# A change to a kernel

A Trainium2 kernel in Tile for eight cores. Each change is traced through the code before it is run; then its result is given, and at the end why.

## The inputs

From the reference program:

~~~python
D_MODEL = 1024
BATCH = 1
SEQ = 1024
DEPTH = 1
EPS = 1e-6
SSD_EXPAND = 2
SSD_D_INNER = SSD_EXPAND * D_MODEL
SSD_HEAD_DIM = 64
SSD_N_HEADS = SSD_D_INNER // SSD_HEAD_DIM
SSD_N_GROUPS = 4
SSD_D_STATE = 128
SSD_GN = SSD_N_GROUPS * SSD_D_STATE
SSD_CONV_DIM = SSD_D_INNER + 2 * SSD_GN
SSD_CONV_WIDTH = 5
SSD_CHUNK = 128
DT_MIN = 0.001
DT_MAX = 0.1
ATTN_N_HEADS = 16
ATTN_N_KV_HEADS = 4
ATTN_HEAD_DIM = 64
ATTN_Q_DIM = ATTN_N_HEADS * ATTN_HEAD_DIM
ATTN_KV_DIM = ATTN_N_KV_HEADS * ATTN_HEAD_DIM
ATTN_WINDOW = 128
ATTN_BLOCK = 128
D_FF = -(-8 * D_MODEL // (3 * 256)) * 256
IN_SIZES = (SSD_D_INNER, SSD_CONV_DIM, SSD_N_HEADS, SSD_N_HEADS,
            ATTN_Q_DIM, ATTN_KV_DIM, ATTN_KV_DIM, D_MODEL, D_MODEL)
IN_PROJ_DIM = sum(IN_SIZES)
kernel_name = 'hybrid_ssd_swa_gated_encoder'
_drawn_inputs = setup_float32
def setup_float32(seed: int = 0) -> dict:
    key = jax.random.key(0)
    ks = jax.random.split(key, 20)
    f32 = jnp.float32
    nrm = lambda k, shape, s: jax.random.normal(k, shape, f32) * s
    gain = lambda k, n: 1.0 + 0.05 * jax.random.normal(k, (DEPTH, n), f32)
    def dt_bias(k):
        u = jax.random.uniform(k, (DEPTH, SSD_N_HEADS), f32)
        dt = jnp.exp(u * (np.log(DT_MAX) - np.log(DT_MIN)) + np.log(DT_MIN))
        return dt + jnp.log(-jnp.expm1(-dt))
    def a_log(k):
        return jnp.log(jax.random.uniform(k, (DEPTH, SSD_N_HEADS), f32, 1.0, 16.0))
    return {
        'x': jax.random.normal(ks[0], (BATCH, SEQ, D_MODEL), f32),
        'pre_mix_norm': gain(ks[1], D_MODEL),
        'w_in': nrm(ks[2], (DEPTH, D_MODEL, IN_PROJ_DIM), D_MODEL ** -0.5),
        'conv_w': nrm(ks[3], (DEPTH, SSD_CONV_WIDTH, SSD_CONV_DIM), SSD_CONV_WIDTH ** -0.5),
        'conv_b': nrm(ks[4], (DEPTH, SSD_CONV_DIM), 0.02),
        'dt_bias_f': dt_bias(ks[5]),
        'dt_bias_b': dt_bias(ks[6]),
        'A_log_f': a_log(ks[7]),
        'A_log_b': a_log(ks[8]),
        'D_skip': 1.0 + 0.1 * jax.random.normal(ks[9], (DEPTH, SSD_N_HEADS), f32),
        'ssd_norm': gain(ks[10], SSD_D_INNER),
        'w_ssd_proj': nrm(ks[11], (DEPTH, SSD_D_INNER, D_MODEL), SSD_D_INNER ** -0.5),
        'attn_sink': nrm(ks[12], (DEPTH, ATTN_N_HEADS), 0.5),
        'w_attn_proj': nrm(ks[13], (DEPTH, ATTN_Q_DIM, D_MODEL), ATTN_Q_DIM ** -0.5),
        'w_out': nrm(ks[14], (DEPTH, D_MODEL, D_MODEL), D_MODEL ** -0.5),
        'post_mix_norm': gain(ks[15], D_MODEL),
        'pre_ffn_norm': gain(ks[16], D_MODEL),
        'w_ffn_in': nrm(ks[17], (DEPTH, D_MODEL, 2 * D_FF), D_MODEL ** -0.5),
        'w_ffn_out': nrm(ks[18], (DEPTH, D_FF, D_MODEL), D_FF ** -0.5),
        'post_ffn_norm': gain(ks[19], D_MODEL),
    }
def setup_float32(seed=0):
    import zlib
    import numpy as np
    out = dict(_drawn_inputs(seed))
    spreads = {}
    factors = {'attn_sink': 5.284}
    for name, (base, spread) in spreads.items():
        noise = np.random.default_rng([zlib.crc32(name.encode()), seed]).standard_normal(out[name].shape)
        drawn = base * np.exp(spread * noise) if base else spread * noise
        out[name] = __import__('jax').numpy.asarray(drawn.astype(out[name].dtype))
    for name, factor in factors.items():
        out[name] = (out[name] * factor).astype(out[name].dtype)
    return out
def setup_inputs():
    return {k: jnp.asarray(v).astype(jnp.bfloat16) for k, v in setup_float32(0).items()}
~~~

## The kernel

This version passes the check below. Lines that stand in the diff are not repeated here, as marked.

~~~python
import math
import concourse.bass as bass
import concourse.tile as tile
from concourse import mybir
from concourse.kernels.custom_comms.operand import DstId, remote_transfer
from concourse.libnrt import PhysicalAddress, get_dma_mask_from_physical, logical_to_physical_core_id
BF = mybir.dt.bfloat16
F32 = mybir.dt.float32
ACT = mybir.ActivationFunctionType
ALU = mybir.AluOpType
GR = [list(range(8))]
EPS = 1e-6
NF = 22
MESH = ("core_a", "core_b", "hbm")
def input_shard_spec():
    return {
        "x": (None, MESH, None),
        "dt_bias_f": (None, MESH),
        "dt_bias_b": (None, MESH),
        "A_log_f": (None, MESH),
        "A_log_b": (None, MESH),
        "D_skip": (None, MESH),
        "attn_sink": (None, MESH),
    }
def kernel(tc, ins, outs):
    nc = tc.nc
    out = outs[0][0]
    pe, dve, act, pool, sp = nc.tensor, nc.vector, nc.scalar, nc.gpsimd, nc.sync
    w_in = ins["w_in"][0]
    from contextlib import ExitStack
    es = ExitStack()
    P = es.enter_context(tc.tile_pool(name="persist", bufs=1))
    PS = es.enter_context(tc.tile_pool(name="ps", bufs=1, space=bass.MemoryType.PSUM))
    NB = {"mm": 2, "ssd": 3, "att": 3}
    def bank(tag="mm", dt=F32):
        return PS.tile([128, 512] if dt == F32 else [128, 1024], dt, name=tag, tag=tag, bufs=NB[tag])
    def T(p, shape, dt, name, **kw):
        return p.tile(shape, dt, name=name, **kw)
    def v4(a):
        return a.rearrange("p (a b) -> p a b", a=4)
    xo = T(P, [128, 1024], BF, "xo")
    sp.dma_start(out=xo[:], in_=ins["x"][0])
    NW = 13
    W = es.enter_context(tc.tile_pool(name="w", bufs=NW))
    def wtile(name):
# ... lines 46 to 73 stand in the diff
    ones = T(P, [128, 128], BF, "ones")
    U = T(A, [128, 2, 128], BF, "U")
    S2 = T(A, [128, 2, 128], BF, "S2")
    dve.memset(ones[:], 1.0)
    def sel(o, cm, step, op, base=0):
        pool.affine_select(out=o, in_=ones[:], pattern=[[step, 128]], compare_op=op, fill=0.0, base=base, channel_multiplier=cm)
    sel(ident[:], 1, -1, ALU.is_equal)
    mhalf = T(P, [128, 1], F32, "mhalf")
    dve.memset(mhalf[:], -0.5)
    def rsq(dst, s0, s1, eps, pl):
        ms = T(pl, [128, 1], F32, "ms", bufs=2)
        dve.tensor_scalar(ms[:], s0, s1, eps, ALU.add, ALU.add)
        pool.tensor_tensor(dst, ms[:], mhalf[:], ALU.pow)
    ss0 = T(B, [128, 2], F32, "ss0")
    junk = T(B, [128, 1024], BF, "junk", tag="junk")
    act.activation(junk[:, 0:512], xo[:, 0:512], ACT.Square, accum_out=ss0[:, 0:1])
    dve.tensor_tensor_reduce(out=junk[:, 512:1024], in0=xo[:, 512:1024], in1=xo[:, 512:1024], scale=1.0, scalar=0.0,
                             op0=ALU.mult, op1=ALU.add, accum_out=ss0[:, 1:2])
    r0 = T(B, [128, 1], F32, "r0")
    rsq(r0[:], ss0[:, 0:1], ss0[:, 1:2], 1024 * EPS, B)
    vps = bank("ssd", BF)
    pe.transpose(vps[:, 0:8], pm8[:], ident[0:8, 0:8])
    pmT = T(B, [128, 8], F32, "pmT")
    dve.tensor_copy(pmT[:], vps[:, 0:8])
    dg = T(B, [128, 128], BF, "dg")
    dve.tensor_scalar(dg[:], ident[:], r0[:], 32.0, ALU.mult, ALU.mult)
    hTo = T(B, [128, 2, 512], BF, "hTo")
    dist = T(B, [128, 384], F32, "dist")
    hi_ = T(B, [128, 16], mybir.dt.int32, "hi_")
    hf = T(B, [128, 16], F32, "hf")
    slo = T(B, [128, 16], F32, "slo")
    slm = T(B, [128, 2], F32, "slm")
    hTs = [W.tile([128, 8, 2, 128], BF, name=f"hT{q}", tag="wc") for q in range(4)]
    for hh in range(2):
        p = bank("att")
        for d in range(4):
            pe.matmul(p[:, d * 128:(d + 1) * 128], lhsT=xo[:, (hh * 4 + d) * 128:(hh * 4 + d + 1) * 128], rhs=dg[:], start=True, stop=True)
        for q in range(2):
            k0 = hh * 4 + q * 2
            dve.tensor_tensor(hTo[:, hh, q * 256:(q + 1) * 256].rearrange("p (a b) -> p a b", a=2), p[:, q * 256:(q + 1) * 256].rearrange("p (a b) -> p a b", a=2),
                              pmT[:, k0:k0 + 2].unsqueeze(2).to_broadcast([128, 2, 128]), ALU.mult)
    with tc.collective(replica_groups=GR, shared_outs=[t[:] for t in hTs], sems=4) as cc:
        incs = []
        for hh in range(4):
            incs.append(cc.remote_dma_broadcast_einops(hTs[hh][:].rearrange("p r k l -> p r (k l)"), hTo[:, hh // 2, (hh % 2) * 256:(hh % 2) * 256 + 256], remote_sem=cc.sems[hh], repeat="R p f -> S p R f"))
        for hh in range(4):
            cc.wait_inc(cc.sems[hh], incs[hh], acquire=[hTs[hh][:]])
    def hT(k, r0_, nr):
        t = hTs[k // 2]
        return t[:, r0_, k % 2, :] if nr == 1 else t[:, r0_:r0_ + nr, k % 2, :]
    stream = []
    for nm, nk in (("w_attn_proj", 8), ("w_ssd_proj", 16), ("w_out", 8)):
        for i in range(nk // 2):
            stream.append((ins[nm][0][i * 256:(i + 1) * 256, :].rearrange("(k p) c -> p k c", p=128), 2))
    wfi = ins["w_ffn_in"][0]
    for j in range(11):
        for o in (0, 2816):
            stream.append((wfi[:, o + j * 256:o + (j + 1) * 256].rearrange("(k p) c -> p k c", p=128), 8))
    for i in range(11):
        stream.append((ins["w_ffn_out"][0][i * 256:(i + 1) * 256, :].rearrange("(k p) c -> p k c", p=128), 2))
    got = []
    def pull(p, n, eng=sp, hold=None):
        for _ in range(n):
            if len(got) == len(stream):
                return
            src, a = stream[len(got)]
            t = p.tile([128, 2048], BF, name="wc", tag="wc")
            v = t[:].rearrange("p (a b) -> p a b", a=a)
            if hold is not None:
                dve.tensor_copy(t[:, 0:1], hold)
                hold = None
            eng.dma_start(out=v, in_=src)
            got.append(v)
    wpm = T(P, [128, 1024], BF, "wpm")
    wpf = T(P, [128, 1024], BF, "wpf")
    wg, wz = wtile("wg"), wtile("wz")
    wdv = T(B, [128, 8, 72], BF, "wdv")
    dve.tensor_copy(wdv[:, 0, 0:1], hTo[:, 1, 511:512])
    gate = colload(wdv[:, :, 0:64], g * 64 + 6464, 64)
# ... lines 153 to 174 stand in the diff
    pool.iota(dist_i, pattern=[[-1, 384]], base=128, channel_multiplier=1)
    dve.tensor_copy(dist[:], dist_i)
    act.activation(dist[:], dist[:], ACT.Abs)
    pool.iota(hi_[:], pattern=[[1, 16]], base=1, channel_multiplier=0)
    dve.tensor_copy(hf[:], hi_[:])
    act.activation(slo[:], hf[:], ACT.Exp, scale=-0.5 * math.log(2.0))
    dve.tensor_copy(slm[:], slo[:, bass.ds(pidv * 2, 2)])
    bias = T(A, [128, 2, 384], F32, "bias")
    for h in range(2):
        dve.tensor_scalar(bias[:, h, :], dist[:], slm[:, h:h + 1], None, ALU.mult)
        pool.affine_select(out=bias[:, h, :], in_=bias[:, h, :], pattern=[[1, 384]], compare_op=ALU.is_ge, fill=1e30, base=0, channel_multiplier=-1)
        pool.affine_select(out=bias[:, h, :], in_=bias[:, h, :], pattern=[[-1, 384]], compare_op=ALU.is_ge, fill=1e30, base=256, channel_multiplier=1)
    scf = T(P, [128, 22], F32, "scf")
    dve.tensor_copy(scf[:], sc[:])
    nsk = T(P, [128, 2], F32, "nsk")
    dve.tensor_scalar(nsk[:], sc[:, 20:22], -1.0, None, ALU.mult)
# ... lines 191 to 205 stand in the diff
    def pmm(p, w, c0, n, k):
        pe.matmul(v4(p[:]), lhsT=w[:, k, c0:c0 + 128], rhs=hT(k, n * 4, 4), start=(k == 0), stop=(k == 7))
    def proj(w, c0, n, evac, tag="mm"):
        p = bank(tag)
        for k in range(8):
            pmm(p, w, c0, n, k)
        evac(n, p)
# ... lines 213 to 225 stand in the diff
        for c4 in range(4):
            c = q4 * 4 + c4
            for k in range(8):
                pe.matmul(p[:, c4 * 128:c4 * 128 + 72], lhsT=hT(k, c, 1), rhs=wdv[:, k, :], start=(k == 0), stop=(k == 7))
        pv = v4(p[:])
# ... lines 231 to 237 stand in the diff
    act.activation(ax[:], ax[:], ACT.Exp, scale=-1.0)
    act.activation(ax[:], ax[:], ACT.Ln, bias=1.0)
    dve.tensor_scalar(dt[:], dtr2, 0.0, None, ALU.max)
    dve.tensor_tensor(dt[:], dt[:], ax[:], ALU.add)
    af = T(A, [128, 8, 8], F32, "af")
    abf = T(A, [128, 8, 8], BF, "abf")
    dt3 = dt[:].rearrange("p (c a) -> p c a", a=8)
    dt4 = dt[:].rearrange("p (c d h) -> p c d h", d=2, h=4)
    dve.tensor_tensor(af[:], dt3, An[:].unsqueeze(1).to_broadcast([128, 8, 8]), ALU.mult)
    dve.tensor_copy(abf[:], af[:])
    cps = bank("ssd")
    ab2 = abf[:].rearrange("p a b -> p (a b)")
    pe.matmul(cps[:, 0:64], lhsT=S2[:, 0, :], rhs=ab2, start=True, stop=True)
    pe.matmul(cps[:, 64:128], lhsT=S2[:, 1, :], rhs=ab2, start=True, stop=True)
    pe.matmul(cps[:, 128:192], lhsT=ones[:], rhs=ab2, start=True, stop=True)
    ecu = T(A, [128, 3, 8, 2, 4], F32, "ecu")
    act.activation(ecu[:].rearrange("p a b c d -> p (a b c d)"), cps[:, 0:192], ACT.Exp)
    wst = T(A, [128, 8, 2, 4], F32, "wst")
    for d in range(2):
        dve.scalar_tensor_tensor(out=wst[:, :, d, :], in0=dt4[:, :, d, :], scalar=0.25, in1=ecu[:, d, :, d, :], op0=ALU.mult, op1=ALU.mult)
    decS = T(A, [128, 6, 2, 4], F32, "decS")
# ... lines 259 to 292 stand in the diff
        act.copy(kpad[64:128, 1, n * 512:(n + 1) * 512], p[64:128, :])
# ... lines 294 to 301 stand in the diff
            dve.tensor_scalar(au[:, 0, h, :], U[:, 0, :], af[:, c, h:h + 1], None, ALU.mult)
        pool.tensor_tensor(au[:, 1, :, :], U[:, 1, :].unsqueeze(1).to_broadcast([128, 4, 128]),
                           abf[:, c, 4:8].unsqueeze(2).to_broadcast([128, 4, 128]), ALU.mult)
        abc = T(A, [128, 2, 4, 64], BF, "abc", bufs=2)
        pool.tensor_copy(abc[:], abf[:, c, :].rearrange("p (d h) -> p d h", d=2).unsqueeze(3).to_broadcast([128, 2, 4, 64]))
        sg = bank("ssd")
        for d in range(2):
            pe.matmul(sg[:], lhsT=S2[:, d, :], rhs=au[:, d, :, :].rearrange("p a b -> p (a b)"), start=(d == 0), stop=(d == 1))
        act.activation(Eall[:, c, :, :].rearrange("p a b -> p (a b)"), sg[:], ACT.Exp)
        eap = bank("ssd")
        for d in range(2):
            for t in range(2):
# ... lines 314 to 335 stand in the diff
        if Hd is not None:
            pe.matmul(R_[:], lhsT=ident[:], rhs=Hd[:], start=True, stop=False)
        for d, c in ((0, i), (1, 7 - i)):
            pe.matmul(R_[:, d * 256:(d + 1) * 256], lhsT=xbS[:, c, 256:384], rhs=xw[:, c, d, :, :].rearrange("p a b -> p (a b)"), start=(Hd is None), stop=(Hd is None or d == 1))
        if i < 6:
            Hd = T(A, [128, 512], BF, "Hd", bufs=2)
            dve.tensor_tensor(Hd[:].rearrange("p (a b) -> p a b", b=64), R_[:].rearrange("p (a b) -> p a b", b=64),
                              decS[:, i, :, :].rearrange("p a b -> p (a b)").unsqueeze(2).to_broadcast([128, 8, 64]), ALU.mult)
        act.copy(Hs[:, i, :], R_[:])
    asend = T(A, [128, 8, 3, 128], BF, "asend")
    for gq in range(2):
        rs = T(A, [128, 8], F32, "rs", bufs=2)
        pr = T(A, [128, 8, 384], BF, "pr", bufs=2)
        mn = T(A, [128, 8], F32, "mn", bufs=2)
        for b4 in range(4):
            b = gq * 4 + b4
            k0, k1 = max(0, b - 1), min(8, b + 2)
            nk = (k1 - k0) * 128
            bo = (k0 - b + 1) * 128
            for h in range(2):
                j = b4 * 2 + h
                p = bank("att")
                pe.matmul(p[:, 0:nk], lhsT=qT[:, b * 128:(b + 1) * 128], rhs=kpad[:, h, k0 * 128:k1 * 128], start=True, stop=True)
                s = T(A, [128, 384], F32, "s", bufs=3)
                dve.tensor_tensor_reduce(out=s[:, 0:nk], in0=p[:, 0:nk], in1=bias[:, h, bo:bo + nk], scale=1.0, scalar=nsk[:, h:h + 1],
                                         op0=ALU.add, op1=ALU.min, accum_out=mn[:, j:j + 1])
                act.activation(pr[:, j, 0:nk], s[:, 0:nk], ACT.Exp, bias=mn[:, j:j + 1], scale=-1.0, accum_out=rs[:, j:j + 1])
        sk = T(A, [128, 8], F32, "sk", bufs=2)
        dve.tensor_tensor(sk[:].rearrange("p (a b) -> p a b", b=2), mn[:].rearrange("p (a b) -> p a b", b=2),
                          scf[:, 20:22].unsqueeze(1).to_broadcast([128, 4, 2]), ALU.add)
        act.activation(sk[:], sk[:], ACT.Exp)
        dve.tensor_tensor(sk[:], sk[:], rs[:], ALU.add)
        dve.reciprocal(sk[:], sk[:])
        for b4 in range(4):
            b = gq * 4 + b4
            k0, k1 = max(0, b - 1), min(8, b + 2)
            nb = k1 - k0
            pTs = []
            for h in range(2):
                j = b4 * 2 + h
                dd = T(A, [128, 128], BF, "dd", bufs=2)
                dve.tensor_scalar(dd[:], ident[:], sk[:, j:j + 1], None, ALU.mult)
                tp = bank("att")
                for i in range(nb):
                    pe.matmul(tp[:, i * 128:(i + 1) * 128], lhsT=pr[:, j, i * 128:(i + 1) * 128], rhs=dd[:], start=True, stop=True)
                pT = T(A, [128, 384], BF, "pT", bufs=4)
                act.copy(pT[:, 0:nb * 128], tp[:, 0:nb * 128])
                pTs.append(pT)
            op = bank("att")
            for h in range(2):
# ... lines 386 to 392 stand in the diff
    for t in range(2):
        for n in range(2):
            def evz(n, p, t=t):
                th = T(A, [128, 512], BF, "th", bufs=2)
# ... lines 397 to 408 stand in the diff
    def a2a(dst, src):
        with tc.collective(replica_groups=GR, shared_outs=[dst], sems=1) as cc:
            (recv,) = cc.sems
# ... lines 412 to 419 stand in the diff
    for c in range(8):
        cs = slice(c * 128, (c + 1) * 128)
        xdt = xdtb[c % 3]
        xv = xbS[:, c, 0:256].rearrange("p (t h q) -> p t h q", t=2, h=2)
        for d in range(2):
# ... lines 425 to 433 stand in the diff
        dirs = [d for d in range(2) if not (d == 0 and c == 0) and not (d == 1 and c == 7)]
        for d in dirs:
            st = c - 1 if d == 0 else 6 - c
            for t in range(2):
# ... lines 438 to 444 stand in the diff
            o = yd[:, t * 128:(t + 1) * 128]
            pe.matmul(o, lhsT=Dg[:, t, :], rhs=xbc[t][:, cs], start=True, stop=False)
            for d in range(2):
                for hh in range(2):
                    pe.matmul(o, lhsT=xdt[:, d, t, hh * 128:(hh + 1) * 128], rhs=Mt[:, d, 2 * t + hh, :], start=False, stop=False)
            for d in dirs:
                pe.matmul(o, lhsT=ident[:], rhs=t1[:, d * 256 + t * 128:d * 256 + (t + 1) * 128], start=False, stop=(d == dirs[-1]))
        dve.tensor_tensor(ysend[:, c, :, :].rearrange("p a b -> p (a b)"), yd[:, 0:256], sz[:, c, :, :].rearrange("p a b -> p (a b)"), ALU.mult)
# ... lines 453 to 460 stand in the diff
    x1b = T(C, [128, 1024], BF, "x1b")
    h2 = T(C, [128, 8, 128], BF, "h2")
    aT = T(C, [128, NF, 128], BF, "aT")
# ... lines 464 to 470 stand in the diff
        pa = bank("att")
        for j in range(4):
            jj = j4 * 4 + j
            for k in range(8):
                pe.matmul(pa[:, j * 128:(j + 1) * 128], lhsT=wat(k)[:, jj * 128:(jj + 1) * 128], rhs=aR[:, k, 2, :], start=(k == 0), stop=(k == 7))
        dve.scalar_tensor_tensor(out=t2[:, j4 * 4:j4 * 4 + 4, :], in0=aR[:, j4 * 4:j4 * 4 + 4, 1, :], scalar=1.0, in1=v4(pa[:]), op0=ALU.add, op1=ALU.mult)
    wpm32 = T(C, [128, 1024], F32, "wpm32")
# ... lines 478 to 486 stand in the diff
    fch = [(got[16 + 2 * j], got[17 + 2 * j]) for j in range(11)]
    pbs = []
    for j4 in range(2):
        pb = bank("mm")
        for j in range(4):
            jj = j4 * 4 + j
            for k in range(16):
                pe.matmul(pb[:, j * 128:(j + 1) * 128], lhsT=wss(k)[:, jj * 128:(jj + 1) * 128], rhs=yR[:, k // 2, k % 2, :], start=(k == 0), stop=(k == 15))
        pbs.append(pb)
        if j4 == 0:
            act.activation(sq[:].rearrange("p a b -> p (a b)"), yR[:].rearrange("p a b c -> p (a b c)"), ACT.Square)
            sp1 = bank("att")
            for k in range(16):
                pe.matmul(sp1[:, 0:1], lhsT=sq[:, k, :], rhs=ones[:, 0:1], start=(k == 0), stop=(k == 15))
            r1 = T(C, [128, 1], F32, "r1")
            ms1 = T(C, [128, 1], F32, "ms1")
            dve.tensor_scalar(ms1[:], sp1[:, 0:1], 1.0 / 2048, 16 * EPS, ALU.mult, ALU.add)
            pool.tensor_tensor(r1[:], ms1[:], mhalf[:], ALU.pow)
            dr = T(C, [128, 128], BF, "dr")
            dve.tensor_scalar(dr[:], ident[:], r1[:], None, ALU.mult)
            rp = bank("att")
            pe.matmul(rp[:, 0:128], lhsT=ones[:], rhs=dr[:], start=True, stop=True)
            dve.scalar_tensor_tensor(out=gaR[:], in0=aR[:, :, 0, :], scalar=1.0, in1=rp[:, 0:128].unsqueeze(1).to_broadcast([128, 8, 128]), op0=ALU.add, op1=ALU.mult)
    for j4 in range(2):
        js = slice(j4 * 4, j4 * 4 + 4)
        t3 = T(C, [128, 4, 128], BF, "t3", bufs=2)
        dve.tensor_tensor(t3[:], v4(pbs[j4][:]), gaR[:, js, :], ALU.mult)
        dve.tensor_tensor(mixT[:, js, :], t3[:], t2[:, js, :], ALU.add)
    def sumsq(src, acc):
        jk = T(C, [128, 512], BF, "jk", bufs=2)
        act.activation(jk[:], src, ACT.Square, accum_out=acc)
    halves = [slice(0, 512), slice(512, 1024)]
    ss2 = T(C, [128, 2], F32, "ss2")
    tts = []
    for n, hs in enumerate(halves):
        po = bank("att")
        for k in range(8):
            pe.matmul(po[:], lhsT=mixT[:, k, :], rhs=wou(k)[:, hs], start=(k == 0), stop=(k == 7))
        sumsq(po[:], ss2[:, n:n + 1])
        tt = T(C, [128, 512], F32, "tt", bufs=2)
        dve.tensor_tensor(tt[:], po[:], wpm32[:, hs], ALU.mult)
        tts.append(tt)
    r2 = T(C, [128, 1], F32, "r2")
    rsq(r2[:], ss2[:, 0:1], ss2[:, 1:2], 4096 * EPS, C)
    ss3 = T(C, [128, 2], F32, "ss3")
    for n, hs in enumerate(halves):
        dve.scalar_tensor_tensor(out=x1b[:, hs], in0=tts[n][:], scalar=r2[:], in1=xo[:, hs], op0=ALU.mult, op1=ALU.add)
        sumsq(x1b[:, hs], ss3[:, n:n + 1])
    r3 = T(C, [128, 1], F32, "r3")
    rsq(r3[:], ss3[:, 0:1], ss3[:, 1:2], 1024 * EPS, C)
    d3 = T(C, [128, 128], BF, "d3")
    dve.tensor_scalar(d3[:], ident[:], r3[:], 32.0, ALU.mult, ALU.mult)
    for n in range(2):
        p = bank("mm")
        for d in range(4):
            pe.matmul(p[:, d * 128:(d + 1) * 128], lhsT=x1b[:, (n * 4 + d) * 128:(n * 4 + d + 1) * 128], rhs=d3[:], start=True, stop=True)
        if n == 0:
            dve.tensor_tensor(h2[:, 0:4, :], v4(p[:]), vT[:, 16:20].unsqueeze(2).to_broadcast([128, 4, 128]), ALU.mult)
        else:
            for d in range(4):
                act.activation(h2[:, 4 + d, :], p[:, d * 128:(d + 1) * 128], ACT.Copy, scale=vT[:, 20 + d:21 + d])
# ... lines 548 to 554 stand in the diff
        pg = bank("ssd")
        for (o, ch) in ((0, gch), (256, uch)):
            for s in range(2):
                for k in range(8):
                    pe.matmul(pg[:, o + s * 128:o + (s + 1) * 128], lhsT=ch[:, k, s * 128:(s + 1) * 128], rhs=h2[:, k, :], start=(k == 0), stop=(k == 7))
        sl = T(C, [128, 256], BF, "sl", bufs=2)
        act.activation(sl[:], pg[:, 0:256], ACT.Silu)
        dve.tensor_tensor(aT[:, 2 * j:2 * j + 2, :].rearrange("p a b -> p (a b)"), pg[:, 256:512], sl[:], ALU.mult)
    ss4 = T(C, [128, 2], F32, "ss4")
    tts = []
    for n, hs in enumerate(halves):
        pf = bank("att")
        for k in range(NF):
            pe.matmul(pf[:], lhsT=aT[:, k, :], rhs=wfo(k)[:, hs], start=(k == 0), stop=(k == NF - 1))
        sumsq(pf[:], ss4[:, n:n + 1])
        tt = T(C, [128, 512], F32, "tt", bufs=2)
        dve.tensor_tensor(tt[:], pf[:], wpf32[:, hs], ALU.mult)
        tts.append(tt)
    r4 = T(C, [128, 1], F32, "r4")
# ... lines 574 to 590 stand in the diff
    ps = list(a.ap[0])
    return bass.AP(a.tensor, a.offset, [ps, [256, 2], [192, 2], [1, 64]])
~~~

## The check

Each version is built for the chip and then run in the instruction-level simulator with its race detector on. The run must end, and the outputs must be finite and agree with the reference within bounds. A version can fail by a data race, a semaphore race, a deadlock, NaN or inf, wrong values, a read of memory that it has not written, or a refusal by the build. The simulator fills memory that was never written with NaN and refuses most reads of bytes that still belong to an earlier tile. Tile gives a tile its slot at its first write; tiles of one tag take their slots in the order in which the code first writes them, while other ready work may be reordered; a deadlock over slots is found when the kernel is built.

## Change 1, to the kernel above

~~~diff
--- before.py
+++ after.py
@@ -46,28 +46,33 @@
         return W.tile([128, 8, 256], BF, name=name, tag="wc")
     A_cm = tc.tile_pool(name="front", bufs=1)
     A = A_cm.__enter__()
+    D_cm = tc.tile_pool(name="ssd", bufs=1, side="right")
+    D = D_cm.__enter__()
     B_cm = tc.tile_pool(name="inproj", bufs=1, side="right")
     B = B_cm.__enter__()
     pm8 = T(B, [8, 128], BF, "pm8")
     sp.dma_start(out=pm8[:], in_=ins["pre_mix_norm"][0].rearrange("(a b) -> a b", b=128))
     pid = sp.partition_id()
     g = pid // 2
+    odd = pid % 2
     pidv = dve.partition_id()
     act.preload_act_table_set("exp_and_others")
     def colload(dst, off, n):
         return sp.dma_start(out=dst, in_=w_in[:, bass.ds(off, n)].rearrange("(k p) c -> p k c", p=128))
-    wx, wbc, wqk = [wtile(nm) for nm in ("wx", "wbc", "wqk")]
+    wx, wqk = [wtile(nm) for nm in ("wx", "wqk")]
+    wbc = T(B, [128, 8, 128], BF, "wbc")
+    colload(wbc[:], odd * 512 + g * 128 + 4096, 128)
     colload(wx[:], pid * 256 + 2048, 256)
     sc = T(P, [128, 22], BF, "sc")
     for j, (nm, n) in enumerate((("dt_bias_f", 4), ("dt_bias_b", 4), ("A_log_f", 4), ("A_log_b", 4), ("D_skip", 4), ("attn_sink", 2))):
         sp.dma_start(out=sc[:, 4 * j:4 * j + n], in_=ins[nm][0:1, :].partition_broadcast(128))
-    V = T(B, [48, 128], BF, "V")
+    V = T(B, [42, 128], BF, "V")
     cw, cb = ins["conv_w"][0], ins["conv_b"]
-    for t, off in ((0, pid * 256), (1, pid * 256 + 128), (2, g * 128 + 2048), (3, g * 128 + 2560)):
+    for t, off in ((0, pid * 256), (1, pid * 256 + 128), (2, odd * 512 + g * 128 + 2048)):
         sp.dma_start(out=V[24 + 5 * t:29 + 5 * t, :], in_=cw[:, bass.ds(off, 128)])
         if t != 1:
             nt = 2 if t == 0 else 1
-            sp.dma_start(out=V[44 + t:44 + t + nt, :], in_=cb[0, bass.ds(off, nt * 128)].rearrange("(t c) -> t c", t=nt))
+            sp.dma_start(out=V[39 + t:39 + t + nt, :], in_=cb[0, bass.ds(off, nt * 128)].rearrange("(t c) -> t c", t=nt))
     sp.dma_start(out=V[0:16, :], in_=ins["ssd_norm"][0].rearrange("(a b) -> a b", b=128))
     sp.dma_start(out=V[16:24, :], in_=ins["pre_ffn_norm"][0].rearrange("(a b) -> a b", b=128))
     ident = T(P, [128, 128], BF, "ident")
@@ -153,22 +158,20 @@
     with tc.issue_after(gate.ins):
         colload(wdv[:, :, 64:68], pid * 4 + 5120, 4)
         colload(wdv[:, :, 68:72], pid * 4 + 5152, 4)
-        colload(wbc[:, :, 0:128], g * 128 + 4096, 128)
-        colload(wbc[:, :, 128:256], g * 128 + 4608, 128)
         colload(wqk[:, :, 0:128], pid * 128 + 5184, 128)
         for d0 in (128, 192):
             colload(wqk[:, :, d0:d0 + 64], g * 64 + 6208, 64)
         for d0, o in ((0, pid * 128 + 6720), (128, pid * 128 + 7744)):
             colload(wg[:, :, d0:d0 + 128], o, 128)
         colload(wz[:], pid * 256, 256)
-        pull(W, 4)
+        pull(W, 5)
         sp.dma_start(out=wpm[:], in_=ins["post_mix_norm"][0:1, :].partition_broadcast(128))
         sp.dma_start(out=wpf[:], in_=ins["post_ffn_norm"][0:1, :].partition_broadcast(128))
     sel(U[:, 0, :], -1, 1, ALU.is_ge)
     sel(U[:, 1, :], 1, -1, ALU.is_ge)
     sel(S2[:, 0, :], 1, -1, ALU.is_gt)
     sel(S2[:, 1, :], -1, 1, ALU.is_gt)
-    Um = T(A, [128, 2, 128], BF, "Um")
+    Um = T(D, [128, 2, 128], BF, "Um")
     dve.tensor_scalar(Um[:], U[:], 0.25, None, ALU.mult)
     dist_t = T(B, [128, 512], mybir.dt.int32, "dist_t", tag="junk")
     dist_i = dist_t[:, 0:384]
@@ -191,15 +194,15 @@
     An = T(A, [128, 8], F32, "An")
     act.activation(An[:], scf[:, 8:16], ACT.Exp)
     dve.tensor_scalar(An[:], An[:], -1.0, None, ALU.mult)
-    raw = [T(A, [128, 1028], BF, f"raw{t}", tag="raw", bufs=4) for t in range(4)]
-    for t in range(4):
+    raw = [T(D, [128, 1028], BF, f"raw{t}", tag="raw", bufs=3) for t in range(3)]
+    for t in range(3):
         pool.memset(raw[t][:, 0:2], 0.0)
         pool.memset(raw[t][:, 1026:1028], 0.0)
     vpad = T(A, [128, 8, 2, 128], BF, "vpad")
     pool.memset(vpad[:], 0.0)
     kpad = T(A, [128, 2, 1024], BF, "kpad")
     pool.memset(kpad[:], 0.0)
-    Dg = T(A, [128, 2, 128], BF, "Dg")
+    Dg = T(D, [128, 2, 128], BF, "Dg")
     for t in range(2):
         for hh in range(2):
             dve.tensor_scalar(Dg[hh * 64:hh * 64 + 64, t, :], ident[hh * 64:hh * 64 + 64, :], scf[hh * 64:hh * 64 + 64, 16 + 2 * t + hh:17 + 2 * t + hh], None, ALU.mult)
@@ -213,13 +216,35 @@
     def evraw(t, n, p, eng=None):
         o = raw[t][:, 2 + n * 512:2 + (n + 1) * 512]
         (act.copy if eng is None else eng.tensor_copy)(o, p[:])
-    grp = [(t, n, bank("mm" if n == 0 else "att")) for t in range(2) for n in range(2)]
+    grp = [(t, n, bank("mm" if t == 2 else "att")) for t in (2, 0) for n in range(2)]
     for kh in range(4):
         for t, n, p in grp:
             for k in range(kh * 2, kh * 2 + 2):
-                pmm(p, wx, t * 128, n, k)
+                pmm(p, wbc if t == 2 else wx, 0, n, k)
             if kh == 3:
                 evraw(t, n, p, dve if n else None)
+    vps = bank("ssd", BF)
+    pe.transpose(vps[:, 0:42], V[:], ident[0:42, 0:42])
+    vT = T(P, [128, 42], F32, "vT")
+    dve.tensor_copy(vT[:], vps[:, 0:42])
+    cbh = T(A, [128, 3], F32, "cbh")
+    dve.tensor_scalar(cbh[:], vT[:, 39:42], 0.5, None, ALU.mult)
+    dgs = T(A, [128, 3, 5, 128], BF, "dgs")
+    for t in (2, 0, 1):
+        for j in range(5):
+            dve.tensor_scalar(dgs[:, t, j, :], ident[:], vT[:, 24 + 5 * t + j:25 + 5 * t + j], None, ALU.mult)
+    xbc = [T(D, [128, 1024], BF, f"xbc{t}") for t in range(2)] + [T(A, [128, 1024], BF, "xbc2")]
+    def conv(t):
+        for n in range(2):
+            p = bank()
+            for j in range(5):
+                pe.matmul(p[:], lhsT=dgs[:, t, j, :], rhs=raw[t][:, j + n * 512:j + n * 512 + 512], start=(j == 0), stop=(j == 4))
+            th = T(A, [128, 512], BF, "th", bufs=2)
+            u = T(A, [128, 512], BF, "u", bufs=2)
+            act.activation(th[:], p[:], ACT.Tanh, bias=cbh[:, t:t + 1], scale=0.5)
+            act.activation(u[:], p[:], ACT.Identity, bias=vT[:, 39 + t:40 + t])
+            dve.scalar_tensor_tensor(out=xbc[t][:, n * 512:(n + 1) * 512], in0=th[:], scalar=1.0, in1=u[:], op0=ALU.add, op1=ALU.mult)
+    conv(2)
     dtr = T(A, [128, 8, 8], F32, "dtr")
     for q4 in range(2):
         p = bank("ssd")
@@ -231,7 +256,7 @@
         dve.tensor_tensor(dtr[:, q4 * 4:q4 * 4 + 4, :], pv[:, :, 64:72], scf[:, 0:8].unsqueeze(1).to_broadcast([128, 4, 8]), ALU.add)
         dve.tensor_copy(vpad[:, q4 * 4:q4 * 4 + 4, 0, 0:64], pv[:, :, 0:64])
         dve.tensor_copy(vpad[:, q4 * 4:q4 * 4 + 4, 1, 64:128], pv[:, :, 0:64])
-    dt = T(A, [128, 64], F32, "dt")
+    dt = T(D, [128, 64], F32, "dt")
     dtr2 = dtr[:].rearrange("p a b -> p (a b)")
     ax = T(A, [128, 64], F32, "ax")
     act.activation(ax[:], dtr2, ACT.Abs)
@@ -259,34 +284,26 @@
     pool.tensor_copy(decS[:, :, 0, :], ecu[:, 2, 1:7, 0, :])
     for i in range(6):
         pool.tensor_copy(decS[:, i, 1, :], ecu[:, 2, 6 - i, 1, :])
-    vps = bank("ssd", BF)
-    pe.transpose(vps[:, 0:48], V[:], ident[0:48, 0:48])
-    vT = T(P, [128, 48], F32, "vT")
-    dve.tensor_copy(vT[:], vps[:, 0:48])
-    cbh = T(A, [128, 4], F32, "cbh")
-    dve.tensor_scalar(cbh[:], vT[:, 44:48], 0.5, None, ALU.mult)
-    dgs = T(A, [128, 4, 5, 128], BF, "dgs")
-    for t in range(4):
-        for j in range(5):
-            dve.tensor_scalar(dgs[:, t, j, :], ident[:], vT[:, 24 + 5 * t + j:25 + 5 * t + j], None, ALU.mult)
-    xbc = [T(A, [128, 1024], BF, f"xbc{t}") for t in range(4)]
-    def conv(t):
-        for n in range(2):
-            p = bank()
-            for j in range(5):
-                pe.matmul(p[:], lhsT=dgs[:, t, j, :], rhs=raw[t][:, j + n * 512:j + n * 512 + 512], start=(j == 0), stop=(j == 4))
-            th = T(A, [128, 512], BF, "th", bufs=2)
-            u = T(A, [128, 512], BF, "u", bufs=2)
-            act.activation(th[:], p[:], ACT.Tanh, bias=cbh[:, t:t + 1], scale=0.5)
-            act.activation(u[:], p[:], ACT.Identity, bias=vT[:, 44 + t:45 + t])
-            dve.scalar_tensor_tensor(out=xbc[t][:, n * 512:(n + 1) * 512], in0=th[:], scalar=1.0, in1=u[:], op0=ALU.add, op1=ALU.mult)
-    for t, w in ((2, 0), (3, 128)):
-        for n in range(2):
-            proj(wbc, w, n, lambda n, p, t=t: evraw(t, n, p))
+    bc = T(D, [128, 2, 1024], BF, "bc")
+    with tc.collective(replica_groups=GR, shared_outs=[bc[:]], sems=1) as cc:
+        for arm in tc.SwitchCoreId([mybir.EngineType.Pool], n=256):
+            rank = arm.logical % 2
+            sends, taken = [], 0
+            for r in range(2):
+                ph = logical_to_physical_core_id(arm.logical - rank + r, arm.node_id_4, trn_type="TRN2")
+                free = get_dma_mask_from_physical(arm.pa.phys, ph) & ~taken
+                mask = sum([1 << e for e in range(16) if free >> e & 1][:8][i_] for i_ in range(8))
+                taken |= mask
+                pa_ = PhysicalAddress.from_phys(ph)
+                sends.append(remote_transfer(dst_ids=[DstId(rid=pa_.rid, pnc=pa_.pnc)], dma_engine_mask=mask, remote_sem=cc.sems[0].sem,
+                                             src=xbc[2][:], dst=bc[:, rank, :]))
+            cc.remote_dma_fused(sends)
+        cc.wait_inc(cc.sems[0], 16, acquire=[bc[:]])
+    bT, cT = bc[:, 0, :], bc[:, 1, :]
+    for n in range(2):
+        proj(wx, 128, n, lambda n, p: evraw(1, n, p))
     conv(0)
     conv(1)
-    conv(2)
-    conv(3)
     qT = T(A, [128, 1024], BF, "qT")
     def evk(n, p):
         dve.tensor_copy(kpad[0:64, 0, n * 512:(n + 1) * 512], p[0:64, :])
@@ -294,8 +311,8 @@
     for n in range(2):
         proj(wqk, 0, n, lambda n, p: act.activation(qT[:, n * 512:(n + 1) * 512], p[:], ACT.Copy, scale=-0.125))
         proj(wqk, 128, n, evk)
-    Eall = T(A, [128, 8, 4, 128], BF, "Eall")
-    EA = T(A, [128, 8, 512], BF, "EA")
+    Eall = T(D, [128, 8, 4, 128], BF, "Eall")
+    EA = T(D, [128, 8, 512], BF, "EA")
     for c in range(8):
         au = T(A, [128, 2, 4, 128], BF, "au", bufs=2)
         for h in range(4):
@@ -314,22 +331,21 @@
                 o = d * 256 + t * 128
                 pe.matmul(eap[:, o:o + 128], lhsT=abc[:, d, 2 * t:2 * t + 2, :].rearrange("p a b -> p (a b)"), rhs=U[:, d, :], start=True, stop=True)
         act.activation(EA[:, c, :], eap[:], ACT.Exp)
-    bT, cT = xbc[2], xbc[3]
-    xbS = T(A, [128, 8, 384], BF, "xbS")
+    xbS = T(D, [128, 8, 384], BF, "xbS")
     xw = T(A, [128, 8, 2, 4, 64], BF, "xw")
     for c2 in (0, 3, 1, 2):
         tp = bank("ssd", BF)
         for ci in range(2):
             cs = slice((c2 * 2 + ci) * 128, (c2 * 2 + ci + 1) * 128)
             for t in range(3):
-                pe.transpose(tp[:, ci * 384 + t * 128:ci * 384 + (t + 1) * 128], xbc[t][:, cs], ident[:])
+                pe.transpose(tp[:, ci * 384 + t * 128:ci * 384 + (t + 1) * 128], (bT if t == 2 else xbc[t])[:, cs], ident[:])
         act.copy(xbS[:, c2 * 2:c2 * 2 + 2, :].rearrange("p a b -> p (a b)"), tp[:, 0:768])
         for ci in range(2):
             c = c2 * 2 + ci
             xv = xbS[:, c, 0:256].rearrange("p (h q) -> p h q", h=4)
             dve.tensor_tensor(xw[:, c, 0, :, :], xv, wst[:, c, 0, :].unsqueeze(2).to_broadcast([128, 4, 64]), ALU.mult)
             pool.tensor_tensor(xw[:, c, 1, :, :], xv, wst[:, c, 1, :].unsqueeze(2).to_broadcast([128, 4, 64]), ALU.mult)
-    Hs = T(A, [128, 7, 512], BF, "Hs")
+    Hs = T(D, [128, 7, 512], BF, "Hs")
     Hd = None
     for i in range(7):
         R_ = bank("ssd")
@@ -386,7 +402,7 @@
                 for i in range(nb):
                     pe.matmul(op[:, 0:128], lhsT=vpad[:, k0 + i, h, :], rhs=pTs[h][:, i * 128:(i + 1) * 128], start=(h == 0 and i == 0), stop=(h == 1 and i == nb - 1))
             dve.tensor_copy(asend[:, b, 2, :], op[:, 0:128])
-    sz = T(A, [128, 8, 2, 128], BF, "sz")
+    sz = T(D, [128, 8, 2, 128], BF, "sz")
     for t in range(2):
         for n in range(2):
             proj(wg, t * 128, n, lambda n, p, t=t: act.activation(asend[:, n * 4:n * 4 + 4, t, :], v4(p[:]), ACT.Tanh, scale=0.5))
@@ -397,12 +413,11 @@
                 act.activation(th[:], p[:], ACT.Tanh, scale=0.5)
                 dve.scalar_tensor_tensor(out=sz[:, n * 4:n * 4 + 4, t, :], in0=v4(th[:]), scalar=1.0, in1=v4(p[:]), op0=ALU.add, op1=ALU.mult)
             proj(wz, t * 128, n, evz)
-    B_cm.__exit__(None, None, None)
-    pull(W, 9)
+    pull(W, 8)
     for i in range(8):
         for kk in range(2):
             v = got[4 + i][:, kk, :]
-            dve.tensor_scalar(v, v, vT[:, 2 * i + kk:2 * i + kk + 1], None, ALU.mult)
+            act.activation(v, v, ACT.Copy, scale=vT[:, 2 * i + kk:2 * i + kk + 1])
     yR = T(P, [128, 8, 2, 128], BF, "yR")
     aR = T(P, [128, 8, 3, 128], BF, "aR")
     f2 = lambda a: a.rearrange("p a b c -> p a (b c)")
@@ -412,8 +427,13 @@
             inc = cc.remote_dma_broadcast_einops(dst, src, remote_sem=recv, rearrange="R p S f -> S p R f")
             cc.wait_inc(recv, inc, acquire=[dst])
     a2a(f2(aR[:]), f2(asend[:]))
+    B_cm.__exit__(None, None, None)
+    A_cm.__exit__(None, None, None)
+    N3 = 14
+    W3 = es.enter_context(tc.tile_pool(name="w3", bufs=N3, reuse_waits="tile"))
+    pull(W3, 6)
     ysend = sz
-    xdtb = [T(A, [128, 1028], BF, f"xdt{i}", tag="raw", bufs=4) for i in range(3)]
+    xdtb = [T(D, [128, 1028], BF, f"xdt{i}", tag="raw", bufs=3) for i in range(3)]
     for t in xdtb:
         pool.memset(t[:], 0.0)
     xdtb = [t[:, 0:1024].rearrange("p (a b c) -> p a b c", a=2, b=2) for t in xdtb]
@@ -425,9 +445,9 @@
             pool.tensor_tensor(pad_view(xdt[:, d, :, :]), xv, dt4[:, c, d, :].rearrange("p (t h) -> p t h", t=2).unsqueeze(3).to_broadcast([128, 2, 2, 64]), ALU.mult)
         cb_ = bank("ssd")
         pe.matmul(cb_[:, 0:128], lhsT=bT[:, cs], rhs=cT[:, cs], start=True, stop=True)
-        cbm = T(A, [128, 2, 128], BF, "cbm", bufs=2)
+        cbm = T(D, [128, 2, 128], BF, "cbm", bufs=2)
         dve.tensor_tensor(cbm[:], cb_[:, 0:128].unsqueeze(1).to_broadcast([128, 2, 128]), Um[:], ALU.mult)
-        Mt = T(A, [128, 2, 4, 128], BF, "Mt", bufs=3)
+        Mt = T(D, [128, 2, 4, 128], BF, "Mt", bufs=3)
         for d in range(2):
             (dve if d == 0 else pool).tensor_tensor(Mt[:, d, :, :], Eall[:, c, :, :], cbm[:, d, :].unsqueeze(1).to_broadcast([128, 4, 128]), ALU.mult)
         yo = bank("ssd")
@@ -438,7 +458,7 @@
                 o = d * 256 + t * 128
                 pe.matmul(yo[:, o:o + 128], lhsT=Hs[:, st, o:o + 128], rhs=cT[:, cs], start=True, stop=True)
         lo, hi = dirs[0] * 256, dirs[-1] * 256 + 256
-        t1 = T(A, [128, 512], BF, "t1", bufs=2)
+        t1 = T(D, [128, 512], BF, "t1", bufs=2)
         dve.tensor_tensor(t1[:, lo:hi], yo[:, lo:hi], EA[:, c, lo:hi], ALU.mult)
         yd = bank("mm")
         for t in range(2):
@@ -453,8 +473,8 @@
     a2a(f2(yR[:]), f2(ysend[:]))
     ylast = T(P, [128, 1], BF, "ylast")
     dve.tensor_copy(ylast[:], ysend[:, 7, 1, 127:128])
-    A_cm.__exit__(None, None, None)
-    C = es.enter_context(tc.tile_pool(name="back", bufs=1, reuse_waits="tile"))
+    D_cm.__exit__(None, None, None)
+    C = es.enter_context(tc.tile_pool(name="back", bufs=1, side="right", reuse_waits="tile"))
     t2 = T(C, [128, 8, 128], BF, "t2")
     mixT = T(C, [128, 8, 128], BF, "mixT")
     x1 = T(C, [128, 1024], F32, "x1")
@@ -464,7 +484,7 @@
     ob = T(C, [128, 1024], BF, "ob")
     sq = T(C, [128, 16, 128], BF, "sq")
     gaR = T(C, [128, 8, 128], BF, "gaR")
-    og = T(C, [128, 8, 1024], BF, "og")
+    og = T(C, [128, 7, 1024], BF, "og")
     rows = lambda o: (lambda k: got[o + k // 2][:, k % 2, :])
     wat, wss, wou, wfo = rows(0), rows(4), rows(12), rows(38)
     for j4 in range(2):
@@ -478,9 +498,10 @@
     dve.tensor_scalar(wpm32[:], wpm[:], 32.0, None, ALU.mult)
     wpf32 = T(C, [128, 1024], F32, "wpf32")
     dve.tensor_scalar(wpf32[:], wpf[:], 32.0, None, ALU.mult)
-    N3 = 17
-    W3 = es.enter_context(tc.tile_pool(name="w3", bufs=N3, reuse_waits="tile"))
-    pull(W3, N3, hold=ylast[:])
+    pull(W3, N3 - 6, hold=ylast[:])
+    N4 = 6
+    W4 = es.enter_context(tc.tile_pool(name="w4", bufs=N4, side="right", reuse_waits="tile"))
+    pull(W4, N4)
     pull(W, NW)
     pull(W3, N3)
     assert len(got) == 49
@@ -548,7 +569,7 @@
     act.preload_act_table_set("silu_and_others")
     for n, hs in enumerate(halves):
         dve.scalar_tensor_tensor(out=x1[:, hs], in0=tts[n][:], scalar=r2[:], in1=xo[:, hs], op0=ALU.mult, op1=ALU.add)
-    for r in range(8):
+    for r in range(7):
         dve.memset(og[:, r, :], 0.0)
     for j in range(11):
         gch, uch = fch[j]
@@ -574,17 +595,20 @@
     rsq(r4[:], ss4[:, 0:1], ss4[:, 1:2], 1024 * EPS, C)
     for n, hs in enumerate(halves):
         dve.scalar_tensor_tensor(out=ob[:, hs], in0=tts[n][:], scalar=r4[:], in1=x1[:, hs], op0=ALU.mult, op1=ALU.add)
+    sp.dma_start(out=out[0:128, :], in_=ob[:])
     with tc.collective(replica_groups=GR, shared_outs=[og[:]], sems=1) as cc:
         for arm in tc.SwitchCoreId([mybir.EngineType.Pool], n=256):
             rank = arm.logical % 8
             phys = [logical_to_physical_core_id(arm.logical - rank + r, arm.node_id_4, trn_type="TRN2") for r in range(8)]
             masks = [get_dma_mask_from_physical(p_, phys[0]) for p_ in phys]
             pa0 = PhysicalAddress.from_phys(phys[0])
-            cc.remote_dma_fused([remote_transfer(dst_ids=[DstId(rid=pa0.rid, pnc=pa0.pnc)], dma_engine_mask=masks[rank], remote_sem=cc.sems[0].sem,
-                                                 src=ob[:], dst=og[:, rank, :])])
-            if rank == 0:
-                cc.wait_inc(cc.sems[0], sum(m.bit_count() for m in masks), acquire=[og[:]])
-    sp.dma_start(out=out.rearrange("(r p) f -> p r f", p=128), in_=og[:])
+            if rank:
+                cc.remote_dma_fused([remote_transfer(dst_ids=[DstId(rid=pa0.rid, pnc=pa0.pnc)], dma_engine_mask=masks[rank], remote_sem=cc.sems[0].sem,
+                                                     src=ob[:], dst=og[:, rank - 1, :])])
+            else:
+                cc.wait_entry_barrier(synchronizes=[og[:]])
+                cc.wait_inc(cc.sems[0], sum(m.bit_count() for m in masks[1:]), acquire=[og[:]])
+    sp.dma_start(out=out[128:1024, :].rearrange("(r p) f -> p r f", p=128), in_=og[:])
     es.close()
 def pad_view(ap):
     a = ap.copy()
~~~

### Trace

1. Hunks in order.
   - 46: new pool D (right, under B), `odd`, `wbc` moved to B as [128,8,128], V cut from 48 to 42 rows.
   - 153: two wbc loads dropped, `pull(W, 5)`, Um to D.
   - 191: three raws (tag raw, bufs=3) and Dg to D.
   - 213: first group is t=2 and t=0; vps/vT/dgs/conv move up; `conv(2)`.
   - 231: dt to D.
   - 259: `bc` and a collective, 2 sends per core, wait of 16; raw[1] projected later.
   - 294, 314: Eall, EA, xbS, Hs to D; bT from bc.
   - 386, 397: sz to D, `pull(W, 8)`, weight scaling moves to ACT.
   - 412, 425, 438: B and A exit after the `aR` exchange, W3 (14) opened with 6 pulls, xdt/cbm/Mt/t1 to D.
   - 453, 464, 478: D exits, C on the right, og 7 rows, W4 (6).
   - 548, 574: 7 memsets, direct ob store, ranks 1 to 7 send, rank 0 waits.

2. V rows. Taps are at `24 + 5 * t`: t=0 24-28, t=1 29-33, t=2 34-38. Biases are at `39 + t`: t=0 with nt=2 fills 39-40, t=2 fills 41. With 0-15 and 16-23, all 42 rows are written. The transpose writes an even count of 42 bf16 columns from the bank's start, so the PSUM pairing rule for 2-byte transposes leaves no stray half-word. cbh reads 39:42 and conv reads `39 + t`. Rows and reads agree.

3. Channels. In w_in the conv part starts at 2048, so B is at 4096+g*128 and C at 4608+g*128. `odd * 512 + g * 128 + 4096` gives B on even cores and C on odd ones. conv_w uses 2048 or 2560, likewise. For pid 5, g=2, odd=1: C of group 2. The pair 2g, 2g+1 shares g. The receiver slot is `rank = arm.logical % 2`, so bc[:,0] is B and bc[:,1] is C, as `bT, cT` reads them.

4. First projections. grp holds t=2 in two "mm" banks and t=0 in two of three "att" banks. `pmm(p, wbc if t == 2 else wx, 0, n, k)` takes columns 0:128 of each, right for both. Raw[1] comes from `proj(wx, 128, ...)` before `conv(1)`. dgs is filled in order 2, 0, 1 before `conv(2)`, and raw edges are zeroed for all three. Each bank is closed by k=7 stop; groups in different banks cannot clear each other's bits.

5. Pair exchange count. Each core sends r=0 and r=1, eight engine bits each, disjoint through `taken`. A receiver gets 8 from the even core and 8 from the odd one: 16, equal to `cc.wait_inc(cc.sems[0], 16, acquire=[bc[:]])`. Only full arrival of both reaches 16. Can one sender supply 16 to one receiver? No, each sends once per receiver. The mask expression indexes eight entries; with fewer than eight free engines it would raise in the build. The mask function's result is not printed, and neither is `arm.pa.phys`; this remains open.

6. Does a write into the partner's bc arrive too early? bc is in `shared_outs`, the form by which hTs is protected, and bc is a fresh D tile. The source xbc[2] is complete after conv(2), both halves being written by DVE, and the fused send names it as `src`, so Tile sees the read.

7. xbc[2] sits in A, which exits after the attention exchange; W3 loads then overwrite it. Arrival of 16 locally does not show that the send to the partner has finished reading. Its release therefore depends on the accessor's own completion, which `src=xbc[2][:]` declares. asend is in the same position behind `remote_dma_broadcast_einops`. The collective helper's local completion is not printed; a residual risk.

8. Names read after A exits: xdt, cbm, Mt, t1, xbS, dt (dt4), Um, Eall, EA, Hs, Dg, xbc[0], xbc[1], bc and sz are all in D; ident, ones, vT, mhalf, xo, wpm, wpf, aR, yR and ylast are in P. B names (wbc, wdv, V, hTo) likewise. No dangling read.

9. Pool order. Left: P, W, A, then W3 after A exits. Right: D, B; B exits, D exits, then C, W4. `es.close()` unwinds W4, C, W3, W. Each exit is at the top of its side.

10. Tag wc in W: wx, wqk, four hT, wg, wz make 8, plus 5 pulls make 13. `pull(W, 8)` reuses exactly those eight, giving got 0-12; got[4..11] exist for scaling. W3: 13-18, then 19-26; W4: 27-32; W again: 33-45; W3 again: 46-48. Total 49, as the assert asks. Slots of 0-12 are freed by wat, wss and wou(12), whose readers need only got 0-15, all issued earlier on SP. 46-48 need 13-15 (wou). No cycle forms: with `reuse_waits="tile"` the first W3 pulls wait for the users of A's tiles on their own bytes, and those users run without SP.

11. raw tag: three raws then three xdt with bufs=3. xdt i waits for conv's last read of its slot, long past. Its memset covers all 1028 columns.

12. Space, limit about 212,800 bytes, 32-byte rounding. Front: W 53248, P 17344, D 58720 (raw 6240, Eall+EA 16384, Mt 6144, Hs 7168, xbS 6144, the rest 16640), A 69696 (pr 12288, xw 8192, asend 6144, s 4608, the rest 38464), B 9984. The sum is 208992, leaving about 3,800. Middle: 53248+17344+57344+58720=186656. Back: C is 58688 (og 14336, aT 5632, x1, sq, wpm32, wpf32, tt 4096 each, the rest 18240), W4 24576; 53248+17344+57344+58688+24576=211200, leaving about 1,600. It fits in both tight phases.

13. ACT scaling: `act.activation(v, v, ACT.Copy, scale=vT[...])` is in place, SBUF bf16, with an fp32 [128,1] scale; legal, and Copy is in every table set by the Trainium skill's page on ScalarE activation LUTs.

14. Last collective. Ranks 1-7 write og[:, rank-1], rows 0-6, and rank 0 waits for `masks[1:]`, the same senders. Rank 0's memsets of 7 rows precede the collective, and `wait_entry_barrier(synchronizes=[og[:]])` takes the barrier it no longer meets by sending. Row rank-1 lands at out rows 128*rank, and ob covers 0:128. The two stores touch disjoint rows. On other ranks og holds zeros, all written, so no NaN.

15. Weighing. Counts, rows, slots, lifetimes and space all close. The riskiest new access is the pair write into bc, closed by `cc.wait_inc(cc.sems[0], 16, acquire=[bc[:]])`. What stays open is the engine mask having eight free bits for both targets, and the release of xbc[2] after its remote read. The forecast is that the version should pass.

Verdict before the run: it passes the check (chance of passing: 77 in 100).

### Result

The version failed with a semaphore race.

~~~text
concourse.bass_interp.WorkerRaceCondition: Worker process crashed during simulation: 4 (exit code 1), 5 (exit code 1)
Worker 4 raised bass_rust.SemaphoreRace: core 0 (I-1482) increments semaphore 255:monotonic_255 from 32 to 34 and is ordered neither after Pool (I-478)'s wait for it >= 32 nor after core 1 (I-468) (incremented it to 18), core 6 (I-468) (incremented it to 20), core 2 (I-468) (incremented it to 22), core 0 (I-468) (incremented it to 24), core 7 (I-468) (incremented it to 26), core 4 (I-468) (incremented it to 28), core 5 (I-468) (incremented it to 30), core 3 (I-468) (incremented it to 32), which that wait counted: on hardware it may land first and be what that wait saw instead.
(The other workers' errors are in this exception's `raised`, and on stderr.)
~~~

## Trying a fix

Core 3's worker reports that its semaphore 255, raised from 16 to 32 by I-468 on all eight cores, was awaited by Pool I-478. Core 0's I-1482 then adds 2 with no order behind either. Eight senders of 2 do not match the pair sends, which add 8 each. The pattern fits entry signals: likely the first 16 belong to `hTs`, I-468 to `bc` and I-1482 to `aR`. The change's `bc` collective signals all cores, but its data reaches a core only from its pair. Core 0 can therefore finish the exchange and signal for `aR` while core 3 still waits for, say, core 6. A repair must give every core proof that all eight passed that wait. A small all-core broadcast in the same collective supplies it, read into `aR` before its signal. The pair sends stay. The last collective is also partial, but none follows it.

~~~diff
--- before.py
+++ after.py
@@ -286,5 +286,7 @@
         pool.tensor_copy(decS[:, i, 1, :], ecu[:, 2, 6 - i, 1, :])
     bc = T(D, [128, 2, 1024], BF, "bc")
-    with tc.collective(replica_groups=GR, shared_outs=[bc[:]], sems=1) as cc:
+    tok = T(D, [128, 8, 64], BF, "tok")
+    with tc.collective(replica_groups=GR, shared_outs=[bc[:], tok[:]], sems=2) as cc:
+        tinc = cc.remote_dma_broadcast_einops(tok[:], ones[:, 0:64], remote_sem=cc.sems[1], repeat="R p f -> S p R f")
         for arm in tc.SwitchCoreId([mybir.EngineType.Pool], n=256):
             rank = arm.logical % 2
@@ -300,4 +302,5 @@
             cc.remote_dma_fused(sends)
         cc.wait_inc(cc.sems[0], 16, acquire=[bc[:]])
+        cc.wait_inc(cc.sems[1], tinc, acquire=[tok[:]])
     bT, cT = bc[:, 0, :], bc[:, 1, :]
     for n in range(2):
@@ -421,4 +424,5 @@
     yR = T(P, [128, 8, 2, 128], BF, "yR")
     aR = T(P, [128, 8, 3, 128], BF, "aR")
+    pool.tensor_copy(aR[:, 0, 0, 0:1], tok[:, 0, 0:1])
     f2 = lambda a: a.rearrange("p a b c -> p a (b c)")
     def a2a(dst, src):
~~~

Each core sends `tok` only after its entry wait. The copy into `aR` waits for all eight sends, 16 in all, and the `aR` entry signal must follow that local write. This orders core 0's next signal after core 3's wait. `tok` adds 1024 bytes to D, within the about 3,800 that the trace leaves. The risks are the helper accepting 128-byte rows, its standing beside the arms in one collective, and a second fault so far hidden, such as reuse around `xbc[2]`. Chance of passing: 70 in 100.

The patched version passed the check.

The pass confirms that the added order is enough for this check; no hunk was run alone, and the patched version was not run on a chip. It cures the ordering the check reported. `bc` keeps its pair sends, while the copy of one column of `tok` into `aR` makes the `aR` entry signal wait for all eight cores. That gives up some freedom to signal early, plus 1024 bytes in D. No printed line maps the instruction numbers to collectives, but the only order added runs from the `bc` collective's sends to the `aR` signal, and with it the report is gone. The sentence "A repair must give every core proof that all eight passed that wait" is stricter than the rule: order after the increments that each wait counted would also do. "The last collective is also partial, but none follows it" holds.

## Why change 1 failed

The rule that decides the case is the message's own: an increment must follow the wait, or follow the increments which that wait counted. In the all-core exchanges of the version before the change, the data from all eight cores could give that proof, since each core sends its data only after its own entry wait. A core that has used all eight arrivals knows that all eight waits are past.

In the `bc` exchange that the change adds, `for r in range(2)` leaves a core with arrivals from its own pair alone. A core's entry signal leaves before its entry wait, so having received it proves nothing about that wait.

On a chip no harm is shown by the printed code or message, although the message warns that the increment may land first; only the checker objects (not run).

The trace in hindsight. Step 5 counted only the data semaphore: "16, equal to `cc.wait_inc(cc.sems[0], 16, acquire=[bc[:]])`". That sum is right, but it says nothing about the entry signals between collectives.

Step 6 asked about an early write and closed it with "the form by which hTs is protected". For the data written into `bc`, the message does not contradict that answer. The step stopped there, without asking which cores each one hears from after the barrier. `replica_groups=GR` holds all eight cores, while `for r in range(2)` sends to two. Following core 0 through the pair exchange into `a2a` while core 3 stood at its barrier would have shown the gap. Step 14 even met a barrier, in `wait_entry_barrier`, yet carried it to no earlier collective.

Step 15 names the count of 16 as what closes the pair write. It orders the arrival of data in `bc`, not the next round's signal after the waits of the six cores outside the pair. Its list of what stays open leaves that signal out, and its forecast that the version should pass was false.

To carry over. When an exchange inside a replica group sends data between only some of its cores, check the next collective's signal from each core to each other core. Where it raises the same semaphore that the receiver's present entry wait is on, it must be ordered after that wait, or after the increments which that wait counts; data received from every core, each sent after its own wait, is one way to get that order.
